# A change to a kernel

A Trainium2 kernel in raw Bass for eight cores. Each change is traced through the code before it is run; then its result is given, and at the end why.

## The inputs

From the reference program:

~~~python
D_MODEL = 1024
BATCH = 16
SEQ = 2048
DEPTH = 2
GRID_W = 64
CTX_LEN = 256
N_EVEN = (DEPTH + 1) // 2
N_ODD = DEPTH // 2
A_WIDTH = D_MODEL // 2
DIFF_HEADS = 4
DIFF_DH = 64
DIFF_VDIM = 2 * DIFF_DH
DIFF_QK = DIFF_HEADS * 2 * DIFF_DH
B_WIDTH = DIFF_HEADS * DIFF_VDIM
EVEN_IN = 3 * A_WIDTH + 2 * DIFF_QK + B_WIDTH
EVEN_MIX = A_WIDTH + B_WIDTH
C_WIDTH = D_MODEL // 2
C_GROUPS = 4
C_GROUP_DIM = C_WIDTH // C_GROUPS
NA_HEADS = 8
NA_DH = 64
D_WIDTH = NA_HEADS * NA_DH
ODD_IN = C_WIDTH + 3 * D_WIDTH
ODD_MIX = C_WIDTH + D_WIDTH
NA_KR_MAX = 8
NA_KC = 16
D_FF = 2816
N_EXPERTS = 8
TOP_K = 2
D_FF_EXPERT = 3584
ROPE_THETA = 10000.0
LN_EPS = 1e-5
RMS_EPS = 1e-5
Q_BLOCK = 128
NEG_INF = -1e30
DEEPNORM_ALPHA = (2 * DEPTH) ** 0.25
DEEPNORM_BETA = (8 * DEPTH) ** -0.25
kernel_name = 'hybrid_diffusion_conv_diffattn_fnet_natten_moe'
def setup_inputs(seed: int = 0) -> dict:
    key = jax.random.key(seed)
    ks = jax.random.split(key, 32)
    d = D_MODEL
    beta = DEEPNORM_BETA
    def nrm(k, shape, scale):
        return jax.random.normal(k, shape, jnp.float32) * scale
    return {
        'x': nrm(ks[0], (BATCH, SEQ, d), 1.0),
        'c': nrm(ks[1], (BATCH, d), 1.0),
        'ctx': nrm(ks[2], (BATCH, CTX_LEN, d), 1.0),
        'c_ctx': nrm(ks[3], (d,), 1.0),
        'w_mod': nrm(ks[4], (DEPTH, d, 6 * d), d ** -0.5),
        'b_mod': nrm(ks[5], (DEPTH, 6 * d), 0.02),
        'ln_g': 1.0 + nrm(ks[6], (DEPTH, 2, d), 0.02),
        'ln_b': nrm(ks[7], (DEPTH, 2, d), 0.02),
        'e_w_in': nrm(ks[8], (N_EVEN, d, EVEN_IN), d ** -0.5),
        'e_conv': nrm(ks[9], (N_EVEN, 3, A_WIDTH), 3 ** -0.5),
        'e_lam_q1': nrm(ks[10], (N_EVEN, DIFF_DH), 0.1),
        'e_lam_k1': nrm(ks[11], (N_EVEN, DIFF_DH), 0.1),
        'e_lam_q2': nrm(ks[12], (N_EVEN, DIFF_DH), 0.1),
        'e_lam_k2': nrm(ks[13], (N_EVEN, DIFF_DH), 0.1),
        'e_subln_g': 1.0 + nrm(ks[14], (N_EVEN, DIFF_VDIM), 0.02),
        'e_w_o': nrm(ks[15], (N_EVEN, EVEN_MIX, d), beta * EVEN_MIX ** -0.5),
        'e_ffn_gate': nrm(ks[16], (N_EVEN, d, D_FF), d ** -0.5),
        'e_ffn_up': nrm(ks[17], (N_EVEN, d, D_FF), d ** -0.5),
        'e_ffn_down': nrm(ks[18], (N_EVEN, D_FF, d), beta * D_FF ** -0.5),
        'o_w_in': nrm(ks[19], (N_ODD, d, ODD_IN), d ** -0.5),
        'o_rpb': nrm(ks[20], (N_ODD, NA_HEADS, 2 * NA_KR_MAX - 1, 2 * NA_KC - 1), 0.1),
        'o_w_o': nrm(ks[21], (N_ODD, ODD_MIX, d), beta * ODD_MIX ** -0.5),
        'o_router': nrm(ks[22], (N_ODD, d, N_EXPERTS), d ** -0.5),
        'o_exp_gate': nrm(ks[23], (N_ODD, N_EXPERTS, d, D_FF_EXPERT), d ** -0.5),
        'o_exp_up': nrm(ks[24], (N_ODD, N_EXPERTS, d, D_FF_EXPERT), d ** -0.5),
        'o_exp_down': nrm(ks[25], (N_ODD, N_EXPERTS, D_FF_EXPERT, d), beta * D_FF_EXPERT ** -0.5),
    }
~~~

## The kernel

This version passes the check below. Parts that the changes do not touch are left out, as marked.

~~~python
import contextlib
import itertools
import math
import numpy as np
import ml_dtypes
import concourse.bass as bass
import concourse.mybir as mybir
from concourse.ap import AP
from concourse.bass_utils import run_bass_kernel_spmd
F32 = mybir.dt.float32
BF16 = mybir.dt.bfloat16
I32 = mybir.dt.int32
# ... lines 13 to 17 left out
D = 1024
L = 2048
LC = 256
TT = L + LC
NT = TT // 128
DEPTH = 2
ALPHA = (2 * DEPTH) ** 0.25
LN_EPS = 1e-5
# ... lines 26 to 28 left out
N_EXP = 8
D_FFE = 3584
GRID_W = 64
CHE = D_FFE // 128
NGRP = CHE // 4
TM = 512
MAXROW = 4096 + TM
class Sched:
# ... lines 37 to 39 left out
        self.ops = []
        self._stack = []
    def op(self, eng, fn, reads=(), writes=(), tile=None, alts=None):
        self.ops.append(dict(eng=eng, fn=fn, reads=tuple(reads), writes=tuple(writes),
                             dma=False, semkey=None, barrier=False, tile=tile, alts=alts))
    def dma(self, queue, fn, reads=(), writes=(), semkey=None, free=False, tile=None, pace=None):
        assert semkey is not None
        self.ops.append(dict(eng=queue, fn=fn, reads=tuple(reads), writes=tuple(writes),
                             dma=True, semkey=semkey, barrier=False, free=free, tile=tile, alts=(fn, fn), pace=pace))
    def capture(self):
        self._stack.append(self.ops)
        self.ops = []
    def end_capture(self):
        c = self.ops
        self.ops = self._stack.pop()
        return c
    def extend_interleaved(self, lists):
        n = max(len(l) for l in lists)
        for i in range(n):
            for l in lists:
                if i < len(l):
                    self.ops.append(l[i])
    def barrier(self, fn):
        self.ops.append(dict(eng="dve", fn=fn, reads=(), writes=(), dma=False, semkey=None,
                             barrier=True))
    def run(self):
        nc = self.nc
        ops = self.ops
# ... lines 68 to 147 left out
                key = ("dma", o["semkey"])
# ... lines 149 to 154 left out
        before = {}
# ... lines 156 to 166 left out
        waited = {e: {} for e in self.ENGS}
# ... lines 168 to 176 left out
                if key[0] == "dma" and issued.get(key, 0) > val and not (o["dma"] and ("dma", o["semkey"]) == key):
                    print("SCHED WARNING: partial DMA-sem wait", key, val, issued[key], "op", i, o["eng"])
            if o["dma"]:
                issued[("dma", o["semkey"])] = sig[i][1]
# ... lines 181 to 187 left out
        with contextlib.ExitStack() as st:
# ... lines 189 to 194 left out
            def make(engname):
                def emit(eng, items, mode):
                    for (i, wl) in items:
                        for key, val in wl:
                            eng.wait_ge(sems[key], val)
                        o = ops[i]
                        fn = o["fn"] if mode == 3 else (o["alts"][mode - 1] if mode else None)
                        s = sig[i]
                        if fn is None and s is None:
                            continue
                        inst = fn(eng) if fn is not None else eng.nop()
                        if s is not None:
                            assert inst is not None, "op %d returned no instruction" % i
                            inst.then_inc(sems[s[0]], s[2])
                def bulk(eng, items, tile):
                    pre = dict(before[tile])
                    for _, wl in items:
                        for key, val in wl:
                            if key[0] == "dma" and sigop[(key, val)] < first[tile]:
                                pre[key] = max(val, pre.get(key, 0))
                    for key, val in pre.items():
                        eng.wait_ge(sems[key], val)
                    ns = sum(1 for i, _ in items if sig[i] is not None)
                    if ns:
                        self.tick(engname, eng).then_inc(sems[("eng", engname)], ns)
                    post = {}
                    for _, wl in items:
                        for key, val in wl:
                            post[key] = max(val, post.get(key, 0))
                    for key, val in post.items():
                        if val > pre.get(key, 0) and key != ("eng", engname):
                            eng.wait_ge(sems[key], val)
                def body(eng):
                    for n_, (tile, grp) in enumerate(itertools.groupby(streams[engname], key=lambda x: ops[x[0]].get("tile"))):
                        items = list(grp)
                        if tile is None:
                            emit(eng, items, 3)
                            continue
                        with eng.register("md_%s_%d" % (engname, n_)) as r:
                            eng.reg_load(r, self.mode_ap(tile))
                            with eng.If_eq(r, 3):
                                emit(eng, items, 3)
                            with eng.Else():
                                with eng.If_eq(r, 2):
                                    emit(eng, items, 2)
                                with eng.Else():
                                    with eng.If_eq(r, 1):
                                        emit(eng, items, 1)
                                    with eng.Else():
                                        if engname == "sp":
                                            emit(eng, items, 0)
                                        else:
                                            bulk(eng, items, tile)
                return body
            block.tensor(make("pe"))
            block.scalar(make("act"))
            block.vector(make("dve"))
            block.gpsimd(make("pool"))
            block.sync(make("sp"))
def host_consts():
# ... lines 255 to 258 left out
    row = (t // GRID_W).astype(np.float32)
# ... lines 260 to 297 left out
def flat_ap(t, offset, dims):
    return AP(t, offset, [list(d) for d in dims])
class K:
    def __init__(self, NB=2, stop=None, dumps=()):
        self.NB = NB
        self.R = NB + 1
# ... lines 304 to 307 left out
        self.S = Sched(nc)
        self.T = {}
        T = self.T
        T["x"] = nc.dram_tensor("x", [NB, L, D], F32, kind="ExternalInput")
        T["c"] = nc.dram_tensor("c", [NB, D], F32, kind="ExternalInput")
        T["ctx"] = nc.dram_tensor("ctx", [NB, LC, D], F32, kind="ExternalInput")
# ... lines 314 to 320 left out
        T["hs"] = nc.dram_tensor("hs", [N_EXP * MAXROW * D * 2], U8, kind="Internal")
# ... lines 322 to 334 left out
        T["modv"] = nc.dram_tensor("modv", [2, self.R, 6144], F32, kind="Internal")
        T["xres"] = nc.dram_tensor("xres", [NB, TT, D], F32, kind="Internal")
# ... lines 337 to 344 left out
    def view(self, off, shape, dt):
        esz = 4 if dt == F32 else 2
        nel = int(np.prod(shape))
        nb = nel * esz
        assert off % 4 == 0 and off + nb <= self.ARENA_BYTES, (off, nb, self.ARENA_BYTES)
        a = self.arena[:, off // 2: (off + nb) // 2]
        if dt == F32:
            a = a.bitcast(F32)
        if len(shape) == 2:
            a = a.rearrange("p (a b) -> p a b", a=shape[0])
        elif len(shape) == 3:
            a = a.rearrange("p (a b c) -> p a b c", a=shape[0], b=shape[1])
        return a
# ... lines 358 to 365 left out
    def phase_barrier(self):
        bt = self.bar_tile
        self.S.barrier(lambda e: e.memset(bt[:, 0:1], 0.0))
    def build(self):
        nc = self.nc
        S = self.S
        self.final_reads = []
        with contextlib.ExitStack() as st:
            self.hfm = st.enter_context(nc.sbuf_tensor("hfm", [128, 8, TT], BF16))
# ... lines 375 to 381 left out
            NG = self.NB * 4
# ... lines 383 to 393 left out
            self.rslot = st.enter_context(nc.sbuf_tensor("rslot", [128, NG, 8], U32))
            self.rp = st.enter_context(nc.sbuf_tensor("rp", [128, NG, 2, 4], F32))
            self.mtf = st.enter_context(nc.sbuf_tensor("mtf", [128, 8, 32], F32))
            self.mtg = st.enter_context(nc.sbuf_tensor("mtg", [128, 4, 32], F32))
            self.mti = st.enter_context(nc.sbuf_tensor("mti", [128, 16, 32], I32))
            self.rpadu = st.enter_context(nc.sbuf_tensor("rpadu", [128, 4, 8], U32))
            self.zt = st.enter_context(nc.sbuf_tensor("zt", [128, 1024], BF16))
# ... lines 401 to 406 left out
            S.dma("sp", lambda e: e.dma_start(out=self.ident[:], in_=T["ident"].ap()), writes=["ident"], semkey="c_ident")
            S.dma("sp", lambda e: e.dma_start(out=self.ones[:], in_=T["ones"].ap()), writes=["ones"], semkey="c_ones")
            S.dma("sp", lambda e: e.dma_start(out=self.trist[:], in_=T["trist"].ap()), writes=["trist"], semkey="c_trist")
# ... lines 410 to 434 left out
    def mod_list(self, i, ngs, offs, obm, omo, bank):
        S, T, R = self.S, self.T, self.R
        ps = self.psum
        nw = len(offs)
        wm = [self.view(o, (8, 512), F32) for o in offs]
# ... lines 440 to 446 left out
            S.dma("sp", lambda e: e.dma_start(out=wm[k], in_=wsrc), writes=[("wm", k)], semkey=("wm", k))
# ... lines 448 to 450 left out
                  writes=[("bmod", k)], semkey=("bmod", k))
        def group(n):
# ... lines 453 to 467 left out
            S.dma("sp", lambda e: e.dma_start(out=T["modv"].ap()[i][:, ng * 512:(ng + 1) * 512], in_=mo[0:R, :]),
                  reads=[("mo", k2)], writes=[("modv", i, ng)], semkey=("modv", k2))
# ... lines 470 to 481 left out
    def phase_mod(self):
        S, T, R, NB = self.S, self.T, self.R, self.NB
        self.phase_barrier()
        cT = self.view(0, (8, R), F32)
        scT = self.scT
        for r in range(R):
            if r < NB:
                src = flat_ap(T["c"], r * D, [[1, 128], [128, 8], [1, 1]])
            else:
                src = flat_ap(T["c_ctx"], 0, [[1, 128], [128, 8], [1, 1]])
            S.dma("sp", lambda e, src=src, r=r: e.dma_start(out=cT[:, :, r:r + 1], in_=src,
                                                          allow_slow_non_contiguous=True),
# ... lines 494 to 500 stand in the diff
        for n_, nm in enumerate(("e_lam_q1", "e_lam_k1", "e_lam_q2", "e_lam_k2")):
# ... lines 502 to 519 left out
        S.dma("sp", lambda e: e.dma_start(out=sm[:, 10:11], in_=flat_ap(T["e_subln_g"], 0, [[1, 128], [1, 1]])),
# ... lines 521 to 528 stand in the diff
        src = flat_ap(T["modv"], (layer * self.R + row) * 6144 + j * 1024, [[0, 128], [1, 1024]])
        self.S.dma("sp", lambda e: e.dma_start(out=slot_ap, in_=src), reads=[("modv", layer, 2 * j), ("modv", layer, 2 * j + 1)],
                   writes=[key], semkey=key)
    def bc_load_ln(self, slot_ap, key, name, layer, s):
        T = self.T
        src = flat_ap(T[name], (layer * 2 + s) * 1024, [[0, 128], [1, 1024]])
        self.S.dma("sp", lambda e: e.dma_start(out=slot_ap, in_=src), writes=[key], semkey=key)
    def modulate_transpose(self, xt, xkey, sc, sckey, sh, shkey, tmp, tmpkey, hb, hbkey, t, banks, h32=None, h32key=None):
        S = self.S
        ps = self.psum
# ... lines 539 to 547 left out
        for half in range(2):
# ... lines 549 to 563 left out
        S = self.S
# ... lines 565 to 569 left out
        ec = self.epsc(LN_EPS)
# ... lines 571 to 579 left out
    def epsc(self, val):
        if not hasattr(self, "_eps"):
            self._eps = {}
        if val not in self._eps:
            col = 16 + len(self._eps)
            ap = self.small[:, col:col + 1]
            self.S.op("dve", lambda e: e.memset(ap, float(val)), writes=[("epsc", col)])
            self._eps[val] = (ap, ("epsc", col))
        return self._eps[val][0]
# ... lines 589 to 592 left out
A_SCR = 36864
# ... lines 594 to 597 left out
A_WB = 126976
# ... lines 599 to 601 left out
    self.bc = [self.view(A_BC + i * 4096, (1024,), F32) for i in range(6)]
    self.work = [self.view(A_WORK + i * 4096, (1024,), F32) for i in range(6)]
    self.hb = [self.view(A_HB + i * 2048, (1024,), BF16) for i in range(2)]
K.common_views = _k_common_views
def _tile_src(self, b, t):
    T = self.T
# ... lines 608 to 610 left out
K.tile_src = _tile_src
# ... lines 612 to 614 left out
    mv = self.small[:, base + 12:base + 16]
    return st, mv
K.stats_views = _stats_views
def _tm_tile(self, b, layer, t, mode, wr_b=None, wo=None):
    S, T = self.S, self.T
    ps = self.psum
    r = t % 2
    X, Y, W = self.work[r], self.work[2 + r], self.work[4 + r]
    kX, kY, kW = ("wX", r), ("wY", r), ("wW", r)
# ... lines 624 to 626 left out
    bc = self.bc
    if mode == "s1" or (mode == "s3" and layer == 0):
        src, rk = self.tile_src(b, t), []
    else:
        src, rk = T["xres"].ap()[b, t * 128:(t + 1) * 128, :], [("xres", b, t)]
    S.dma("sp", lambda e: e.dma_start(out=X, in_=src), reads=rk, writes=[kX], semkey=kX)
# ... lines 633 to 656 left out
        st_, mv = self.stats_views(r)
# ... lines 658 to 661 left out
        ec = self.epsc(LN_EPS)
# ... lines 663 to 679 left out
                  reads=[kY], writes=[("xres", b, t)], semkey=("xres_st", r))
# ... lines 681 to 686 left out
    for half in range(2):
        bank = min(2 * r + half, 2) if (mode == "s3" and layer == 0) else 2 * r + half
        def tr(e, half=half, bank=bank):
# ... lines 690 to 699 left out
K.tm_tile = _tm_tile
def _tm_phase(self, b, layer, mode, wr_b=None, wo=None):
    S = self.S
    kinds = ("ctx", "lat") if (layer == 0) else ("lat",)
    for kind in kinds:
        row = self.NB if kind == "ctx" else b
        tiles = list(range(0, 2)) if kind == "ctx" else list(range(2, NT))
# ... lines 707 to 718 left out
        for i in range(0, len(tiles), 2):
            lists = []
# ... lines 721 to 728 left out
                self.route_group(b, i // 4)
# ... lines 730 to 746 stand in the diff
    S = self.S
# ... lines 748 to 759 left out
K.load_wst = _load_wst
def _precast(self, n):
    S, T = self.S, self.T
# ... lines 763 to 779 left out
K.precast = _precast
def _proj_fm(self, wst, wkeys, t0, size, bank):
    ps = self.psum
# ... lines 783 to 788 left out
K.proj_fm = _proj_fm
def _rsqrt_act(self, out, in_, scale, epsval, rkeys, wkey, tmp, tmpkey):
    S = self.S
    ec = self.epsc(epsval)
# ... lines 793 to 795 left out
K.rsqrt_act = _rsqrt_act
def _merge_lists(self, lists):
    tot = [len(l) for l in lists]
    pos = [0] * len(lists)
# ... lines 800 to 812 left out
K.merge_lists = _merge_lists
# ... lines 814 to 820 left out
    S, T = self.S, self.T
    ps = self.psum
# ... lines 823 to 848 left out
    S.dma("sp", lambda e: e.dma_start(out=ropec, in_=T["ropec"].ap()), writes=["ropec"], semkey="ropec")
    S.dma("sp", lambda e: e.dma_start(out=ropes, in_=T["ropes"].ap()), writes=["ropes"], semkey="ropes")
# ... lines 851 to 891 left out
        l0 = t0 - 256
        co, si = ropec[:, l0:l0 + 512], ropes[:, l0:l0 + 512]
# ... lines 894 to 935 left out
        b1 = c_bank()
# ... lines 937 to 968 left out
K.l0_proj = _l0_proj
NZD = 9
NET = 12
def _l0_attn(self, b):
    S, T = self.S, self.T
    ps = self.psum
# ... lines 975 to 989 left out
    lt = take(2048, (512,), F32)
# ... lines 991 to 1119 left out
    for n in range(NI):
# ... lines 1121 to 1123 left out
        if n in starts:
            si = starts.index(n)
            if si == 17:
# ... lines 1127 to 1132 stand in the diff
            elif si < 18:
                self.precast(1)
        rest(n)
    self.dump("mixattn_b%d" % b, mix[:, 4:8, :], (128, 4, TT), BF16, [("mixa", hd, ti) for hd in range(4) for ti in range(5)])
K.l0_attn = _l0_attn
K.s2_l0 = _s2_l0
# ... lines 1139 to 1141 left out
K.wo_view = _wo_view
def _wo_prefetch(self, b, layer):
    S, T = self.S, self.T
    wo = self.wo_view(layer)
    wname = "e_w_o" if layer == 0 else "o_w_o"
    S.dma("pool", lambda e: e.dma_start(out=wo[:, :, :], in_=T[wname].ap()[0].rearrange("(k p) n -> p k n", p=128)),
          writes=[("wo", b, layer)], semkey="wo", free=True, pace="pe")
K.wo_prefetch = _wo_prefetch
def _s3(self, b, layer):
    S, T = self.S, self.T
    ps = self.psum
    self.phase_barrier()
    self.common_views()
    mix = self.mix
    wo = self.wo_view(layer)
# ... lines 1157 to 1162 stand in the diff
        N = [bc[3], bc[4]]
        idf = self.view(A_HB, (128,), F32)
        fo = A_HB + 512
        fm = [self.view(fo + i * 32, (8,), F32) for i in range(10)]
        fg, fb = fm[0], fm[1]
    else:
        N = [self.view(63488 + i * 4096, (1024,), F32) for i in range(2)]
        W = [self.view(122880 + i * 4096, (1024,), F32) for i in range(2)]
# ... lines 1171 to 1173 left out
        self.hb8 = [self.view(A_SCR + 10240 + i * 2048, (1024,), BF16) for i in range(8)]
    def xload(i):
# ... lines 1176 to 1178 left out
        if layer == 0:
            src, rk = self.tile_src(b, t), []
        else:
            src, rk = T["xres"].ap()[b, t * 128:(t + 1) * 128, :], [("xres", b, t)]
        S.dma("sp", lambda e: e.dma_start(out=X[i % 3], in_=src), reads=rk, writes=[("tX", i % 3)], semkey=("tX", i % 3))
# ... lines 1184 to 1191 left out
    if layer == 0:
        for k_, (nm, off, rk) in enumerate((("ln_g", 0, []), ("ln_b", 0, []),
                                            ("modv", self.NB * 6144 + 4096, [("modv", 0, 8), ("modv", 0, 9)]), ("modv", self.NB * 6144 + 3072, [("modv", 0, 6), ("modv", 0, 7)]),
# ... lines 1195 to 1201 stand in the diff
            S.op("dve", lambda e, sc=sc, Bk=Bk: e.tensor_tensor(out=Bk, in0=fb, in1=sc, op=ALU.mult), reads=[("fm", 1), ("fm", 2 + 2 * kd)], writes=[("fm", 7 + 2 * kd)])
            S.op("dve", lambda e, sh=sh, Bk=Bk: e.tensor_tensor(out=Bk, in0=Bk, in1=sh, op=ALU.add), reads=[("fm", 7 + 2 * kd), ("fm", 3 + 2 * kd)], writes=[("fm", 7 + 2 * kd)])
# ... lines 1204 to 1208 left out
    def mmA(i):
        t = tiles[i]
        for n_ in range(2):
# ... lines 1212 to 1215 left out
                return ins
# ... lines 1217 to 1223 stand in the diff
            S.op("dve", lambda e, n_=n_, bank=bank: e.tensor_tensor(out=y[:, n_ * 512:(n_ + 1) * 512], in0=ps[:, bank, :], in1=g[:, n_ * 512:(n_ + 1) * 512], op=ALU.mult),
                 reads=[("ps", bank), kg], writes=[kY])
        S.op("dve", lambda e: e.scalar_tensor_tensor(out=y, in0=X[i % 3], scalar=ALPHA, in1=y, op0=ALU.mult, op1=ALU.add),
             reads=[("tX", i % 3), kY], writes=[kY])
        st_, mv = self.stats_views(i % 2)
        sk = ("lnstats", i % 2)
        for hf in range(2):
            S.op("dve", lambda e, hf=hf: e.bn_stats(out=st_[:, hf, :], in_=y[:, hf * 512:(hf + 1) * 512]), reads=[kY], writes=[(sk, hf)])
        S.op("dve", lambda e: e.bn_aggr(out=mv[:, 0:2], in_=st_[:, :, :]), reads=[(sk, 0), (sk, 1)], writes=[(sk, "mv")])
    def actA(i):
        st_, mv = self.stats_views(i % 2)
        sk = ("lnstats", i % 2)
        ec = self.epsc(LN_EPS)
        S.op("act", lambda e: e.activation(out=mv[:, 2:3], in_=mv[:, 1:2], func=AF.Ln, bias=ec, scale=1.0),
             reads=[(sk, "mv"), self.eps_key(LN_EPS)], writes=[(sk, "ln")])
        S.op("act", lambda e: e.activation(out=mv[:, 3:4], in_=mv[:, 2:3], func=AF.Exp, scale=-0.5), reads=[(sk, "ln")], writes=[(sk, "rstd")])
# ... lines 1240 to 1246 stand in the diff
        S.op("act", lambda e: e.activation(out=N[i % 2], in_=y, func=AF.Identity, bias=nmr, scale=mv[:, 3:4]),
# ... lines 1248 to 1258 stand in the diff
            S.op("dve", lambda e: e.tensor_tensor(out=w, in0=w, in1=bc[4], op=ALU.add), reads=[kW, ("bc", 4)], writes=[kW])
    def tr(i):
        src, ks = (N[i % 2], ("tN", i % 2)) if layer == 0 else (W[i % 2], ("tW", i % 2))
        for half in range(2):
# ... lines 1263 to 1271 left out
        for half in range(2):
# ... lines 1273 to 1289 left out
    def logits(i):
        lt = tiles[i] - 2
# ... lines 1292 to 1295 left out
        S.op("pe", mm, reads=[("thT", i % 2, 0), ("thT", i % 2, 1), "wr32"], writes=[("ps", 3)])
# ... lines 1297 to 1302 stand in the diff
        if ok(s_ - 1):
# ... lines 1304 to 1324 left out
        if ok(s_):
# ... lines 1326 to 1338 stand in the diff
    if layer == 0:
        self.dump("hfm2_l%d_b%d" % (layer, b), self.hfm[:, :, :], (128, 8, TT), BF16, self.hfm_keys(0, TT))
K.s3 = _s3
def _router_tile(self, h32, hkey, wr_b, lt, junk, junkkey, r):
    S = self.S
    ps = self.psum
# ... lines 1345 to 1349 left out
    for half in range(2):
        bank = 4 + 2 * r + half
        def trl(e, half=half, bank=bank):
# ... lines 1353 to 1362 left out
        n_ = 0
# ... lines 1364 to 1370 left out
K.router_tile = _router_tile
def _bcast_last(ap, n):
    return ap.unsqueeze(2).to_broadcast([ap.shape[0], ap.shape[1], n])
def _moe_init(self):
    S = self.S
    S.op("dve", lambda e: e.memset(self.rmask[:, :, :], 1.0), writes=["rmask"])
    S.op("dve", lambda e: e.memset(self.rmask[:, :, 0:1], 0.0), reads=["rmask"], writes=["rmask"])
    for e_ in range(N_EXP):
        S.op("dve", lambda e, e_=e_: e.memset(self.ebase[:, e_:e_ + 1], float(e_ * MAXROW)), writes=[("ebase", e_)])
    S.op("dve", lambda e: e.tensor_copy(out=self.rpos[:, :], in_=self.ebase[:, :]),
         reads=[("ebase", e_) for e_ in range(N_EXP)], writes=["rpos"])
# ... lines 1382 to 1389 stand in the diff
    S.op("dve", lambda e: e.tensor_scalar(out=pf, in0=self.rpos[:, :], scalar1=ps[:, 4, 0:1], scalar2=None, op0=ALU.add),
         reads=["rpos", ("ps", 4)], writes=["rpad"])
# ... lines 1392 to 1397 stand in the diff
            S.dma("pool", lambda e, j=j, e_=e_: e.indirect_dma_start(
                T["hs"].ap().bitcast(BF16).rearrange("(r d) -> r d", d=D), bass.IndirectOffsetOnAxis(ap=pu[:, j, e_:e_ + 1], axis=0), self.zt[:, :], None),
# ... lines 1400 to 1405 stand in the diff
    ps = self.psum
    G = b * 4 + g
# ... lines 1408 to 1437 left out
    tot, inc, pos = self.rtot, self.rinc, self.rpos
# ... lines 1439 to 1449 left out
    S.op("dve", lambda e: e.tensor_tensor(out=inc[:, :, :], in0=oh[:, :, :, :].rearrange("p k t e -> p (k t) e"),
# ... lines 1451 to 1462 stand in the diff
    f, g_, ti = self.mtf, self.mtg, self.mti
# ... lines 1464 to 1480 left out
    ex, rw = g_[:, 1, :], g_[:, 2, :]
# ... lines 1482 to 1501 left out
    def emit(slot, src, srck, mul, add):
# ... lines 1503 to 1512 stand in the diff
    S.op("dve", lambda e: e.tensor_scalar(out=zz, in0=zz, scalar1=self.rpos[:, 7:8], scalar2=None, op0=ALU.mult), reads=["mzz", "rpos"], writes=["mzz"])
# ... lines 1514 to 1519 stand in the diff
# ... lines 1520 to 1528 left out
    for e_ in range(N_EXP):
# ... lines 1530 to 1535 left out
def _moe(self):
    S, T = self.S, self.T
# ... lines 1538 to 1544 stand in the diff
    hid = self.view(o, (CHE, 512), BF16)
# ... lines 1546 to 1568 left out
    hsk = [("hs", G, k, t) for G in range(self.NB * 4) for k in range(2) for t in range(4)]
    def loads_g(i, gr):
        w = wg[(i * NGRP + gr) % 3]
        S.dma("sp", lambda e: dyn(e, 1 + gr, i, T["wgub"], 128 * 16384, lambda a: e.dma_start(
            out=w.rearrange("p a b c -> p (a b c)").bitcast(U8), in_=a.rearrange("(p f) -> p f", p=128))),
              tile=i, reads=[("mtt", 1 + gr), ("mtt", 15)] + pck, writes=[("mwg", (i * NGRP + gr) % 3)], semkey=("mwg", (i * NGRP + gr) % 3))
    def loads_d(i, n_):
        S.dma("sp", lambda e: dyn(e, 8 + n_, i, T["wdnb"], 128 * CHE * 1024, lambda a: e.dma_start(
            out=wd[n_].rearrange("p a b -> p (a b)").bitcast(U8), in_=a.rearrange("(p f) -> p f", p=128))),
              tile=i, reads=[("mtt", 8 + n_), ("mtt", 15)] + pck, writes=[("mwd", n_)], semkey=("mwd", n_))
# ... lines 1579 to 1585 stand in the diff
            for s_ in range(4):
# ... lines 1587 to 1642 left out
        S.op("dve", lambda e, s_=s_: e.memset(yo[s_], 0.0), writes=[("myo", s_, 0), ("myo", s_, 1)])
# ... lines 1644 to 1649 stand in the diff
    loads_d(0, 1)
# ... lines 1651 to 1666 left out
def _combine(self):
    S, T = self.S, self.T
    self.phase_barrier()
    NBUF = 6
# ... lines 1671 to 1675 left out
    bufs = []
# ... lines 1677 to 1683 left out
    tiles = [(b, lt) for b in range(self.NB) for lt in range(16)]
    mvs = [self.mtf[:, i:i + 1, :].rearrange("p a b -> p (a b)") for i in range(NBUF)]
    def loads(n):
        b, lt = tiles[n]
        r = n % NBUF
        X, Y1, Y2, Z = bufs[r]
        G, t4 = b * 4 + lt // 4, lt % 4
        S.dma("sp", lambda e: e.dma_start(out=X, in_=T["xres"].ap()[b, 256 + lt * 128:256 + (lt + 1) * 128, :]), writes=[("cX", r)], semkey=("cX", r))
        for k, Y in ((0, Y1), (1, Y2)):
# ... lines 1693 to 1707 stand in the diff
        S.op("dve", lambda e: e.scalar_tensor_tensor(out=Z, in0=X, scalar=ALPHA, in1=Z, op0=ALU.mult, op1=ALU.add),
             reads=[("cX", r), ("cZ", r)], writes=[("cZ", r)])
# ... lines 1710 to 1740 stand in the diff
    S, T = self.S, self.T
    ps = self.psum
    self.phase_barrier()
# ... lines 1744 to 1753 left out
    X = [take(4096, (1024,), F32) for _ in range(2)]
    Y = [take(4096, (1024,), F32) for _ in range(2)]
    W = [take(4096, (1024,), F32) for _ in range(2)]
# ... lines 1757 to 1759 left out
    NG = NCF // 2
# ... lines 1761 to 1855 left out
    for ti, (t0, size) in enumerate(TOK_TILES):
        bo = 2 if ti == 0 else 5
        for c in range(NCF):
# ... lines 1859 to 1870 left out
            if c % 2 == 1:
# ... lines 1872 to 1877 stand in the diff
                bank = 4 + n_
# ... lines 1879 to 1888 left out
            if s_ == size // 128 - 1:
# ... lines 1890 to 1896 stand in the diff
K.ffn_l0 = _ffn_l0
def _precast_ffn(self, n):
    S, T = self.S, self.T
    for _ in range(n):
# ... lines 1901 to 1904 left out
        if i < NCF // 2:
            S.dma("pool", lambda e, i=i: e.dma_start(out=T["wfgub"].ap()[i].rearrange("p (a b) -> (p a) b", b=2048),
                                                     in_=T["wfgu"].ap()[i].rearrange("p (a b) -> (p a) b", b=2048)),
                  writes=[("wfgub", i)], semkey="pf", free=True, pace="pe")
        else:
            q = i - NCF // 2
            S.dma("pool", lambda e, q=q: e.dma_start(out=T["wfdb"].ap()[q].rearrange("p (a b) -> (p a) b", b=1408),
                                                     in_=T["wfd"].ap()[q].rearrange("p (a b) -> (p a) b", b=1408)),
                  writes=[("wfdb", q)], semkey="pf", free=True, pace="pe")
# ... lines 1914 to 2121 left out
    def mul(n):
        u = units[n]
        if u["ra"] is None:
            return
        es = n % 4
        tb = u["j"] % 2
        rows = list(range(u["ra"], u["ra"] + u["nr"]))
        segs = []
        for kind, sel in (("F", [r for r in rows if r < 4]), ("I", [r for r in rows if 4 <= r <= 28]), ("F", [r for r in rows if r > 28])):
            if sel:
                segs.append((kind, sel[0], len(sel)))
        for kind, r0, nr in segs:
            c0 = (r0 - u["ra"]) * 64
            uu = r0 - 2 * u["kb"]
            tab, off = (TF[tb], (uu + 6) * 64) if kind == "F" else (TI[tb], (uu + 3) * 64)
            assert off >= 0 and off + nr * 64 <= (896 if kind == "F" else 576)
            S.op("dve", lambda e, c0=c0, nr=nr, tab=tab, off=off: e.tensor_tensor(
                out=E[es][:, :, c0:c0 + nr * 64], in0=E[es][:, :, c0:c0 + nr * 64], in1=tab[:, :, off:off + nr * 64], op=ALU.mult),
                reads=[("E", es), ("T" + kind, tb)], writes=[("E", es)])
# ... lines 2141 to 2251 left out
~~~

## The check

Each version is built for the chip and then run in the instruction-level simulator with its race detector on. The run must end, and the outputs must be finite and agree with the reference within bounds. A version can fail by a data race, a semaphore race, a deadlock, NaN or inf, wrong values, a read of memory that it has not written, or a refusal by the build. The simulator fills memory that was never written with NaN and refuses most reads of bytes that still belong to an earlier tile. The race detector takes semaphore waits and drains, with what follows from them, as order. Queue order serves between TensorE's matmuls and transposes, except in the row-tile case below; on another engine it does not order a compute instruction's write after an earlier compute instruction's read, whatever the distance. It also counts as data races, when nothing orders them, two engines on one PSUM bank and 32-partition quadrant, reads included; two matmuls from different row tiles of one tiling mode into one bank and quadrant; and two Pool instructions in which different Q7 cores both read or both write the same 16 partitions, the cores being counted from each operand's start partition. A wait on an engine's compute instruction covers its earlier compute instructions. Most reads of SBUF or PSUM bytes last written under another tensor's name are refused, padding included.

## Change 1, to the kernel above

~~~diff
--- before.py
+++ after.py
@@ -494,7 +494,7 @@
                   writes=[("cT", r)], semkey="cT")
         S.op("act", lambda e: e.activation(out=scT[:, :, :], in_=cT[:, :, :], func=AF.Silu),
              reads=[("cT", r) for r in range(R)], writes=["scT"])
-        ml = self.mod_list(0, [0, 1, 2, 3], [4096 + j * 16384 for j in range(4)], 69632, 73728, 7)
+        ml = self.mod_list(0, list(range(12)), [4096 + j * 16384 for j in range(4)], 69632, 143360, 7)
         S.ops.extend(ml[0])
         sm = self.small
         lq = self.view(1024, (4, 64), F32)
@@ -521,8 +521,9 @@
               writes=["gsc0"], semkey="gsc0")
         S.op("dve", lambda e: e.tensor_scalar(out=sm[:, 9:10], in0=sm[:, 10:11], scalar1=1.0 - LAM_INIT0, scalar2=None, op0=ALU.mult),
              reads=["gsc0"], writes=["gsc"])
-        for l in ml[1:]:
+        for l in ml[1:5]:
             S.ops.extend(l)
+        self.ml = ml[5:]
         self.dump("small", sm[:, :], (128, 64), F32, ["gsc", "neglam"])
     def bc_load(self, slot_ap, key, layer, row, j):
         T = self.T
@@ -730,17 +731,17 @@
 K.tm_phase = _tm_phase
 def _s1(self, b):
     S = self.S
-    self.phase_barrier()
+    if b > 0:
+        if self.stop and self.stop.startswith("l0"):
+            self.phase_barrier()
+            self.common_views()
+            self.tm_phase(b, 0, "s1")
+        return
     self.common_views()
-    if b > 0:
-        self.tm_phase(b, 0, "s1")
-        return
     S.capture()
     self.tm_phase(b, 0, "s1")
     main = S.end_capture()
-    mods = self.mod_list(0, list(range(4, 12)), [j * 16384 for j in range(4)], 65536, 69632, 7)
-    S.ops.extend(mods[0])
-    self.merge_lists([[[o] for o in main], mods[1:]])
+    self.merge_lists([[[o] for o in main], self.ml])
 K.s1 = _s1
 TOK_TILES = [(0, 256)] + [(256 + i * 512, 512) for i in range(4)]
 def _load_wst(self, dst, dkey, wap, col0, ncols=128, swap=False):
@@ -1127,6 +1128,7 @@
                 self.wo_prefetch(b, 0)
             if b == 0:
                 if si < 8:
+                    self.zero_first(si)
                     self.precast_ffn(2)
                 elif si % 2 == 0:
                     self.precast(1)
@@ -1157,6 +1159,11 @@
     bc = self.bc
     X = [self.work[i] for i in range(3)]
     Y = [self.work[3 + i] for i in range(3)]
+    if layer == 0:
+        Y += [self.view(143360 + i * 4096, (1024,), F32) for i in range(3)]
+    elif b == 1:
+        Y += [self.view(131584 + i * 4096, (1024,), F32) for i in range(2)]
+    NY = len(Y)
     tiles = list(range(0 if layer == 0 else 2, NT))
     NTL = len(tiles)
     if layer == 0:
@@ -1195,7 +1202,7 @@
                                             ("modv", b * 6144 + 4096, [("modv", 0, 8), ("modv", 0, 9)]), ("modv", b * 6144 + 3072, [("modv", 0, 6), ("modv", 0, 7)]))):
             S.dma("sp", lambda e, k_=k_, nm=nm, off=off: e.dma_start(out=fm[k_].unsqueeze(2), in_=flat_ap(T[nm], off, [[1, 128], [128, 8], [1, 1]]),
                                                                     allow_slow_non_contiguous=True),
-                  reads=rk, writes=[("fm", k_)], semkey=("fm", k_))
+                  reads=rk, writes=[("fm", k_)], semkey=("cout", k_))
         for kd in range(2):
             sc, sh, Gk, Bk = fm[2 + 2 * kd], fm[3 + 2 * kd], fm[6 + 2 * kd], fm[7 + 2 * kd]
             S.op("dve", lambda e, sc=sc, Gk=Gk: e.tensor_tensor(out=Gk, in0=fg, in1=sc, op=ALU.mult), reads=[("fm", 0), ("fm", 2 + 2 * kd)], writes=[("fm", 6 + 2 * kd)])
@@ -1217,7 +1224,7 @@
             S.op("pe", mmo, reads=[("wo", b, layer)], writes=[("ps", bank)])
     def dveA(i):
         t = tiles[i]
-        y, kY = Y[i % 3], ("tY", i % 3)
+        y, kY = Y[i % NY], ("tY", i % NY)
         g, kg = (bc[5], ("bc", 5)) if t < 2 else (bc[0], ("bc", 0))
         for n_ in range(2):
             bank = 4 + 2 * (i % 2) + n_
@@ -1240,7 +1247,7 @@
     def norm(i):
         st_, mv = self.stats_views(i % 2)
         sk = ("lnstats", i % 2)
-        y, kY = Y[i % 3], ("tY", i % 3)
+        y, kY = Y[i % NY], ("tY", i % NY)
         nmr = self.nmr[:, i % 2:i % 2 + 1]
         S.op("dve", lambda e: e.scalar_tensor_tensor(out=nmr, in0=mv[:, 0:1], scalar=-1.0, in1=mv[:, 3:4], op0=ALU.mult, op1=ALU.mult),
              reads=[(sk, "mv"), (sk, "rstd")], writes=[(sk, "nmr")])
@@ -1248,11 +1255,11 @@
              reads=[kY, (sk, "rstd"), (sk, "nmr")], writes=[("tN", i % 2)])
     def dveB(i):
         t = tiles[i]
-        y, kY, n, kN = Y[i % 3], ("tY", i % 3), N[i % 2], ("tN", i % 2)
+        y, kY, n, kN = Y[i % NY], ("tY", i % NY), N[i % 2], ("tN", i % 2)
         S.op("dve", lambda e: e.tensor_tensor(out=y, in0=n, in1=bc[1], op=ALU.mult), reads=[kN, ("bc", 1)], writes=[kY])
         S.op("dve", lambda e: e.tensor_tensor(out=y, in0=y, in1=bc[2], op=ALU.add), reads=[kY, ("bc", 2)], writes=[kY])
         S.dma("sp", lambda e: e.dma_start(out=T["xres"].ap()[b, t * 128:(t + 1) * 128, :], in_=y),
-              reads=[kY], writes=[("xres", b, t)], semkey=("xres_st", i % 3))
+              reads=[kY], writes=[("xres", b, t)], semkey=(("xres_st", i % NY) if i % NY < 3 else ("cX", i % NY)))
         if layer == 1:
             w, kW = W[i % 2], ("tW", i % 2)
             S.op("dve", lambda e: e.tensor_tensor(out=w, in0=y, in1=bc[3], op=ALU.mult), reads=[kY, ("bc", 3)], writes=[kW])
@@ -1297,6 +1304,32 @@
         S.op("dve", lambda e: e.tensor_copy(out=self.rlg[:, lt % 4, :], in_=ps[:, 3, 0:8]), reads=[("ps", 3)], writes=[("rlg", lt % 4)])
         if lt % 4 == 3:
             self.route_group(b, lt // 4)
+    merged = layer == 1 and b == 0 and self.NB > 1
+    if merged:
+        x1 = [self.view(131584 + i * 4096, (1024,), F32) for i in range(2)]
+        h1 = [self.view(161024 + i * 2048, (1024,), BF16) for i in range(2)]
+        c1 = [bc[5], self.view(156928, (1024,), F32)]
+    def s1_load(u):
+        if u in (0, 2):
+            row = self.NB if u == 0 else b + 1
+            for q, j in ((0, 1), (1, 0)):
+                src = flat_ap(T["modv"], row * 6144 + j * 1024, [[0, 128], [1, 1024]])
+                S.dma("sp", lambda e, q=q, src=src: e.dma_start(out=c1[q], in_=src), writes=[("b1", q)], semkey=("bmod", q))
+        S.dma("sp", lambda e: e.dma_start(out=x1[u % 2], in_=self.tile_src(b + 1, u)), writes=[("x1", u % 2)], semkey=("wm", u % 2))
+    def s1_dve(u):
+        xx, kx = x1[u % 2], ("x1", u % 2)
+        S.op("dve", lambda e: e.tensor_tensor(out=xx, in0=xx, in1=c1[0], op=ALU.mult), reads=[kx, ("b1", 0)], writes=[kx])
+        S.op("dve", lambda e: e.tensor_tensor(out=h1[u % 2], in0=xx, in1=c1[1], op=ALU.add), reads=[kx, ("b1", 1)], writes=[("h1", u % 2)])
+    def s1_tr(u):
+        for half in range(2):
+            def tr1(e, half=half):
+                for kk in range(4):
+                    k = half * 4 + kk
+                    ins = e.matmul(ps[:, 3, kk * 128:(kk + 1) * 128], h1[u % 2][:, k * 128:(k + 1) * 128], self.ident[:, :], start=True, stop=True)
+                return ins
+            S.op("pe", tr1, reads=[("h1", u % 2), "ident"], writes=[("ps", 3)])
+            S.op("act", lambda e, half=half: e.copy(out=self.hfm[:, half * 4:(half + 1) * 4, u * 128:(u + 1) * 128], in_=ps[:, 3, :].rearrange("p (a b) -> p a b", a=4)),
+                 reads=[("ps", 3)], writes=[("hfm", u, half)])
     def step(s_):
         def ok(i):
             return 0 <= i < NTL
@@ -1326,13 +1359,20 @@
             actA(s_)
             if (layer == 1 or b == 1) and s_ % 3 == 1:
                 self.precast(1)
+        if merged:
+            if s_ < NT:
+                s1_load(s_)
+            if 0 <= s_ - 1 < NT:
+                s1_dve(s_ - 1)
+            if 0 <= s_ - 2 < NT:
+                s1_tr(s_ - 2)
     if b == 0 and layer == 0:
         S.capture()
     for s_ in range(NTL + 4):
         step(s_)
     if b == 0 and layer == 0:
         main = S.end_capture()
-        mods = self.mod_list(1, list(range(12)), [A_SCR, A_WB, A_WB + 16384], (53248, 71680), 159744, 3)
+        mods = self.mod_list(1, list(range(12)), [A_SCR, A_WB], (53248, 71680), 159744, 3)
         S.ops.extend(mods[0])
         self.merge_lists([[[o] for o in main], mods[1:]])
     self.dump("xres_l%d_b%d" % (layer, b), T["xres"].ap()[b], (TT, D), F32, [("xres", b, t) for t in tiles])
@@ -1382,8 +1422,8 @@
     for i in range(32):
         S.op("dve", lambda e, i=i: e.memset(self.iot[:, i:i + 1], float(i)), writes=[("iot", i)])
     S.op("dve", lambda e: e.memset(self.zt[:, :], 0.0), writes=["zfill"])
-def _pad_rows(self):
-    S, T = self.S, self.T
+def _pad_index(self):
+    S = self.S
     ps = self.psum
     S.op("pe", lambda e: e.matmul(ps[:, 4, 0:1], self.trist[:, :], self.ones[:, 0:1], start=True, stop=True), reads=["trist", "ones"], writes=[("ps", 4)])
     pf = self.rtot[:, :, 0:1].rearrange("p a b -> p (a b)")
@@ -1392,6 +1432,10 @@
     pu = self.rpadu
     for j in range(4):
         S.op("dve", lambda e, j=j: e.tensor_scalar(out=pu[:, j, :], in0=pf, scalar1=float(j * 128), scalar2=None, op0=ALU.add), reads=["rpad"], writes=[("rpu", j)])
+K.pad_index = _pad_index
+def _pad_rows(self):
+    S, T = self.S, self.T
+    pu = self.rpadu
     self.padk = []
     for e_ in range(N_EXP):
         for j in range(4):
@@ -1400,6 +1444,12 @@
                 reads=[("rpu", j), "zfill"], writes=[("pad", e_, j)], semkey=("scat", e_ % 2, j))
             self.padk.append(("pad", e_, j))
 K.pad_rows = _pad_rows
+def _zero_first(self, q):
+    S, T = self.S, self.T
+    hz = flat_ap(T["hs"], q * MAXROW * D * 2, [[4 * 2 * D, 128], [2 * D, 4], [1, 2 * D]]).bitcast(BF16)
+    src = self.zt[:, :].unsqueeze(1).to_broadcast([128, 4, 1024])
+    S.dma("sp", lambda e: e.dma_start(out=hz, in_=src), reads=["zfill"], writes=[("hsz", q)], semkey="hsz", free=True, pace="pe")
+K.zero_first = _zero_first
 K.moe_init = _moe_init
 def _route_group(self, b, g):
     S, T = self.S, self.T
@@ -1451,12 +1501,13 @@
                                           in1=tot[:, :, :].rearrange("p e k -> p k e"), op=ALU.mult), reads=["rtot", ("roh", 0), ("roh", 1), "rinc"], writes=["rinc"])
     S.op("dve", lambda e: e.tensor_reduce(out=self.rslf[:, :], in_=inc[:, :, :], axis=AX.X, op=ALU.add), reads=["rinc"], writes=["rslf"])
     S.op("dve", lambda e: e.tensor_copy(out=self.rslot[:, G, :], in_=self.rslf[:, :]), reads=["rslf"], writes=[("rslot", G)])
+    hz = [("hsz", q) for q in range(N_EXP)] if G == 0 else []
     for k in range(2):
         for t in range(4):
             hb = self.hb8[(2 + g * 4 + t) % 8]
             S.dma("pool", lambda e, k=k, t=t, hb=hb: e.indirect_dma_start(
                 T["hs"].ap().bitcast(BF16).rearrange("(r d) -> r d", d=D), bass.IndirectOffsetOnAxis(ap=self.rslot[:, G, k * 4 + t:k * 4 + t + 1], axis=0), hb, None),
-                reads=[("hb8", (2 + g * 4 + t) % 8), ("rslot", G)], writes=[("hs", G, k, t)], semkey=("scat", G % 2, k * 4 + t))
+                reads=[("hb8", (2 + g * 4 + t) % 8), ("rslot", G)] + hz, writes=[("hs", G, k, t)], semkey=("scat", G % 2, k * 4 + t))
 K.route_group = _route_group
 def _moe_table(self):
     S = self.S
@@ -1503,10 +1554,6 @@
         S.op("dve", lambda e: e.tensor_scalar(out=v, in0=src, scalar1=float(mul), scalar2=float(add), op0=ALU.mult, op1=ALU.add),
              reads=[srck], writes=["mtv"])
         S.op("dve", lambda e: e.tensor_copy(out=ti[:, slot, :], in_=v), reads=["mtv"], writes=[("mtt", slot)])
-    for gr in range(NGRP):
-        emit(1 + gr, ex, "mex", NGRP * 128 * 16384, gr * 128 * 16384)
-    for n_ in range(2):
-        emit(8 + n_, ex, "mex", 2 * 128 * CHE * 1024, n_ * 128 * CHE * 1024)
     nz, zz = h_[:, 2, :], h_[:, 3, :]
     S.op("dve", lambda e: e.tensor_scalar(out=nz, in0=h_[:, 0, :], scalar1=1.0, scalar2=None, op0=ALU.min), reads=["mth"], writes=["mnz"])
     S.op("dve", lambda e: e.tensor_scalar(out=zz, in0=nz, scalar1=-1.0, scalar2=1.0, op0=ALU.mult, op1=ALU.add), reads=["mnz"], writes=["mzz"])
@@ -1514,6 +1561,11 @@
     S.op("dve", lambda e: e.tensor_tensor(out=rw, in0=rw, in1=nz, op=ALU.mult), reads=["mrw", "mnz"], writes=["mrw"])
     S.op("dve", lambda e: e.tensor_tensor(out=rw, in0=rw, in1=zz, op=ALU.add), reads=["mrw", "mzz"], writes=["mrw"])
     emit(10, rw, "mrw", D * 2, 0)
+    self.pad_index()
+    for gr in range(NGRP):
+        emit(1 + gr, ex, "mex", NGRP * 128 * 16384, gr * 128 * 16384)
+    for n_ in range(2):
+        emit(8 + n_, ex, "mex", 2 * 128 * CHE * 1024, n_ * 128 * CHE * 1024)
     dl = g_[:, 1, 8:16]
     S.op("dve", lambda e: e.tensor_tensor(out=dl, in0=end, in1=n, op=ALU.subtract), reads=["mt", "mex"] + [("mtt", 8 + n_) for n_ in range(2)], writes=["mdl"])
     S.op("dve", lambda e: e.scalar_tensor_tensor(out=dl, in0=dl, scalar=float(TM), in1=self.ebase[:, :], op0=ALU.mult, op1=ALU.subtract),
@@ -1538,7 +1590,6 @@
     ps = self.psum
     self.precast(10000)
     self.phase_barrier()
-    self.pad_rows()
     self.moe_table()
     NTM = self.NTM
     o = 0
@@ -1579,7 +1630,7 @@
     def load_h(i):
         S.dma("pool", lambda e: dyn(e, 10, i, T["hs"], TM * D * 2, lambda a: e.dma_start(
             out=hg[i % 2][:, :, :].bitcast(U8), in_=a.rearrange("(s p d) -> p s d", p=128, d=2 * D))),
-              reads=[("mtt", 10)] + hsk + self.padk, writes=[("mhg", i % 2)], semkey=("mhg", i % 2))
+              reads=[("mtt", 10)] + hsk + (self.padk if i else []), writes=[("mhg", i % 2)], semkey=("mhg", i % 2))
     def trans(i, k2, tile=None):
         bank = 6 + k2 % 2
         def tr(e):
@@ -1644,6 +1695,7 @@
     for eg in ("pe", "act", "dve", "sp"):
         S.op(eg, lambda e: e.nop(), reads=md)
     load_h(0)
+    self.pad_rows()
     for gr in range(3):
         loads_g(0, gr)
     loads_d(0, 0)
@@ -1693,15 +1745,22 @@
             S.dma("pool", lambda e, k=k, Y=Y: e.indirect_dma_start(
                 Y, None, T["ys"].ap()[:, :], bass.IndirectOffsetOnAxis(ap=self.rslot[:, G, k * 4 + t4:k * 4 + t4 + 1], axis=0)),
                 reads=[], writes=[("cY", k, r)], semkey=("cY", k, r))
-    def comp(n):
+    ec = self.epsc(LN_EPS)
+    def mulA(n):
         b, lt = tiles[n]
         r = n % NBUF
         X, Y1, Y2, Z = bufs[r]
         G, t4 = b * 4 + lt // 4, lt % 4
-        p1, p2 = self.rp[:, G, 0, t4:t4 + 1], self.rp[:, G, 1, t4:t4 + 1]
+        p1 = self.rp[:, G, 0, t4:t4 + 1]
+        S.op("act", lambda e: e.mul(out=Y1, in_=Y1, mul=p1), reads=[("cY", 0, r)], writes=[("cY", 0, r)])
+    def dveA(n):
+        b, lt = tiles[n]
+        r = n % NBUF
+        X, Y1, Y2, Z = bufs[r]
+        G, t4 = b * 4 + lt // 4, lt % 4
+        p2 = self.rp[:, G, 1, t4:t4 + 1]
         mv = mvs[r]
         st_ = mv[:, 0:12].rearrange("p (a b) -> p a b", a=2)
-        S.op("act", lambda e: e.mul(out=Y1, in_=Y1, mul=p1), reads=[("cY", 0, r)], writes=[("cY", 0, r)])
         S.op("dve", lambda e: e.scalar_tensor_tensor(out=Y2, in0=Y2, scalar=p2, in1=Y1, op0=ALU.mult, op1=ALU.add),
              reads=[("cY", 0, r), ("cY", 1, r)], writes=[("cY", 1, r)])
         S.op("dve", lambda e: e.tensor_tensor(out=Z, in0=Y2, in1=bcs[2 + b], op=ALU.mult), reads=[("cY", 1, r), ("cbc", 2 + b)], writes=[("cZ", r)])
@@ -1710,31 +1769,45 @@
         for hf in range(2):
             S.op("dve", lambda e, hf=hf: e.bn_stats(out=st_[:, hf, :], in_=Z[:, hf * 512:(hf + 1) * 512]), reads=[("cZ", r)], writes=[("cst", r, hf)])
         S.op("dve", lambda e: e.bn_aggr(out=mv[:, 12:14], in_=st_), reads=[("cst", r, 0), ("cst", r, 1)], writes=[("cmv", r)])
-        ec = self.epsc(LN_EPS)
+    def actA(n):
+        r = n % NBUF
+        mv = mvs[r]
         S.op("act", lambda e: e.activation(out=mv[:, 14:15], in_=mv[:, 13:14], func=AF.Ln, bias=ec, scale=1.0), reads=[("cmv", r)], writes=[("cln", r)])
         S.op("act", lambda e: e.activation(out=mv[:, 15:16], in_=mv[:, 14:15], func=AF.Exp, scale=-0.5), reads=[("cln", r)], writes=[("crs", r)])
+    def norm(n):
+        r = n % NBUF
+        Z = bufs[r][3]
+        mv = mvs[r]
         S.op("dve", lambda e: e.scalar_tensor_tensor(out=mv[:, 16:17], in0=mv[:, 12:13], scalar=-1.0, in1=mv[:, 15:16], op0=ALU.mult, op1=ALU.mult),
              reads=[("cmv", r), ("crs", r)], writes=[("cnm", r)])
         S.op("act", lambda e: e.activation(out=Z, in_=Z, func=AF.Identity, bias=mv[:, 16:17], scale=mv[:, 15:16]),
              reads=[("cZ", r), ("crs", r), ("cnm", r)], writes=[("cZ", r)])
+    def dveB(n):
+        b, lt = tiles[n]
+        r = n % NBUF
+        Z = bufs[r][3]
         S.op("dve", lambda e: e.tensor_tensor(out=Z, in0=Z, in1=bcs[0], op=ALU.mult), reads=[("cZ", r), ("cbc", 0)], writes=[("cZ", r)])
         S.op("dve", lambda e: e.tensor_tensor(out=Z, in0=Z, in1=bcs[1], op=ALU.add), reads=[("cZ", r), ("cbc", 1)], writes=[("cZ", r)])
         S.dma("sp", lambda e: e.dma_start(out=T["out"].ap()[b, lt * 128:(lt + 1) * 128, :], in_=Z), reads=[("cZ", r)], writes=[("out", b, lt)],
               semkey=("cout", r))
         self.final_reads.append(("out", b, lt))
     N = len(tiles)
-    for n in range(min(4, N)):
+    for n in range(4):
         loads(n)
-    for i in range(0, N, 2):
-        lists = []
-        for n in (i, i + 1):
-            S.capture()
-            comp(n)
-            lists.append(S.end_capture())
-        S.extend_interleaved(lists)
-        for n in (i + 4, i + 5):
-            if n < N:
-                loads(n)
+    mulA(0)
+    for n in range(N + 1):
+        if n >= 1:
+            norm(n - 1)
+        if n + 1 < N:
+            mulA(n + 1)
+        if n < N:
+            dveA(n)
+        if n >= 1:
+            dveB(n - 1)
+        if n < N:
+            actA(n)
+        if n + 4 < N:
+            loads(n + 4)
 K.combine = _combine
 NCF = D_FF // 128
 def _ffn_l0(self, b):
@@ -1872,6 +1945,7 @@
                 loads_g(gn + 4)
                 gn += 1
             advance(3.44 * size / 512)
+        self.precast(1 + b)
         for s_ in range(size // 128):
             t = t0 // 128 + s_
             for n_ in range(2):
@@ -1890,7 +1964,6 @@
                 for q in range(4):
                     loads_d(ti + 1, q)
             advance(9.46)
-        self.precast(1 + b)
     advance(1000.0)
     self.dump("xres5_b%d" % b, T["xres"].ap()[b], (TT, D), F32, [("xres", b, t) for t in range(2, NT)])
     self.dump("hfm5_b%d" % b, self.hfm[:, :, :], (128, 8, TT), BF16, self.hfm_keys(0, TT))
~~~

### Trace

1. Hunks in order.
- `phase_mod`: one `mod_list` for 12 groups, weights at 4096..69632, bias at 69632, staging at 143360, bank 7. `ml[1:5]` is emitted here and `ml[5:]` is kept.
- `_s1`: no barrier for b=0, and b>0 returns early.
- `_l0_attn`: `zero_first(si)` for si<8.
- `_s3`: more Y slots (143360.. in layer 0, 131584.. in layer 1 with b=1), semkeys "cout" and "cX", a merged s1 of sample b+1 (x1, h1, c1, PSUM bank 3, hfm), and one `wm` slot fewer.
- `_pad_rows` is split. `pad_index` moves into `moe_table`, and `pad_rows` follows `load_h(0)`.
- `_route_group`: G=0 waits on "hsz".
- `load_h(0)` drops padk.
- `_combine` becomes a software pipeline.
- `_ffn_l0`: `precast` moves earlier.

2. phase_mod and s1 space. The old s1 used 0..65536 for weights, 65536 for bias and 69632.. for staging beside `common_views`. The new weights end at 69632, the bias area lies between 69632 and the old staging's end at 73728, and staging is at 143360. bc, work and hb take 24576 + 24576 + 4096 = 53248 bytes, and 73728 + 53248 = 126976 = `A_WB`, which fits those views starting at 73728. Their constants are in omitted lines. On this layout nothing live meets.

3. Does removing the s1 barrier expose a read? `bc_load` reads `("modv", layer, 2*j)` and `2*j+1`. s1 needs j=0 and 1, so groups 0..3, and these are `ml[1:5]` if entry 0 holds the first loads as `S.ops.extend(ml[0])` suggests. cT and lq sit below 4096, which s1 does not rewrite. The keys carry the order.

4. zero_first. Offset `q * MAXROW * D * 2` with dims [8192,128],[2048,4],[1,2048] covers 512 rows of 2048 bytes, the first tile of expert q. The source is `zt` broadcast over 4, bf16 to bf16, which HWDGE may do. The eight DMAs share "hsz", but G=0 waits on all eight keys, hence the final count. Later scatters are on the same Pool stream, after that wait. The caller of `moe_init`, which writes "zfill", is not printed.

5. s3 layer 0. Extra Y is 143360..155648. The old third `wm` slot was 143360..159744 and is dropped from the list, and mo stays at 159744. For b=0 there is no overlap. The semkeys are `("cX", 3..5)` for stores and `("cout", k)` for fm. In `_combine` those names return only after a barrier.

6. s3 layer 1 merged addresses. N ends at 71680, W spans 122880..131072, x1 131584..139776, c1[1] 156928..161024, and h1 161024..165120. c1[0] is bc[5], which `dveA` uses only for t<2, while layer 1 tiles start at 2. `wo_view(1)` is not printed. Extra Y shares x1's bytes only for b=1, when `merged` is false.

7. Trip counts of the merged part. Layer 1 has NTL=16, so steps run 0..19. Loads cover u=0..17 at steps 0..17, `s1_dve` at 1..18, and `s1_tr` at 2..19. All 18 tiles of hfm are produced. Bank 3 is shared with the logits under key ("ps", 3), and each half is evacuated before the next writer.

8. Which modulation does each tile get? The reference order in `_tm_phase` is ctx tiles 0 and 1 with `row = self.NB`, and latent tiles 2..17 with row b. In the merged code `if u in (0, 2)` loads c1, with `row = self.NB if u == 0 else b + 1`, into one pair of buffers.
- Step 0: `s1_load(0)` fills c1 with row NB=2, and x1[0] with ctx tile 0.
- Step 1: `s1_load(1)` fills x1[1] with ctx tile 1. `s1_dve(0)` uses c1 = row 2, which is right.
- Step 2: `s1_load(2)` comes first. It rewrites ("b1", 0) and ("b1", 1) with row b+1 = 1, and x1[0] with latent tile 0. Then `s1_dve(1)` runs, reading `("b1", 0)` and `("b1", 1)`.
- Step 3: `s1_dve(2)` uses row 1, right.

Can `s1_dve(1)` still meet the old contents? It is appended after the DMA that writes those keys, so its read depends on that DMA. The DMA waits only for step 1's readers. Tile 1, context tokens 128..255 of sample 1, is therefore always scaled and shifted with the latent row of sample 1 instead of the c_ctx row. The access is fully ordered, so no race is reported; the number is simply wrong.

9. Does anything rewrite hfm tile 1 for b=1 afterwards? `_s1(1)` now returns at once, except for the stop/debug branch. So the layer 0 projection of sample 1 reads it. Row 2 and row 1 come from different condition vectors (c_ctx and c[1]), through w_mod of scale d**-0.5. Scale and shift therefore differ by amounts of order one half to one, not by rounding. The error enters 128 context rows: their keys and values, convolution input and mixer output in layer 0. Those keys are seen by every latent query of sample 1, and `_s3` layer 0 processes all 18 tiles, so the wrong context rows also go on toward layer 1. The router's top-2 can flip for latents near a tie. How layer 1 uses context and how wide the bounds are is not printed.

10. pad_index in `moe_table`. It writes `rtot` as "rpad", bank 4 and `rpadu`. "mex" is still read by emits 1..9 before `dl` overwrites g_[:,1,8:16], and `dl` reads ("mtt", 8) and ("mtt", 9). Whether omitted `moe_table` lines keep live values in `rtot` is not visible.

11. load_h(0) against pad_rows. `load_h(0)` reads 512 rows of hs with no pad key, then `pad_rows` scatters zeros from rpos on the same Pool queue. The Trainium skill's DMA page says issue order on a queue does not order two DMAs' completion, so nothing orders that read before the write. Do they touch the same bytes? If tile 0 is expert 0's, they do only when that expert holds fewer than 512 rows. The core has 4096 tokens × 2 = 8192 assignments, 1024 per expert on average. Overlap is possible on a skewed core but does not follow from the code. The zeros make the values agree either way, yet a detector would report it.

12. load_h(i≥1) still reads padk. Tile 0 has data or the pre-zeroed rows, so no unwritten read appears.

13. Combine. Order for n: norm(n-1), mulA(n+1), dveA(n), dveB(n-1), actA(n), loads(n+4). Slots go mod 6. loads(n+4) reuses the slot of n-2, whose dveB ran one trip earlier, and the store key guards Z. The last trip n=32 does norm(31) and dveB(31). `mulA(0)` precedes the loop. Complete.

14. Weighing. The c1 overwrite at step 2 happens on every schedule and gives finite wrong context rows for sample 1. The pad overlap depends on the data. The expected failure is a value mismatch on each core's second sample. What remains uncertain is whether the bounds are loose enough to hide it, and the possible race of step 11.

Verdict before the run: it gives wrong values (chance of passing: 17 in 100).

### Result

The version failed with a data race.

~~~text
RaceCondition: Single-core race (core 0)
WRITE(hs) without proper synchronization with prior op READ(hs) that updates s117 to 16, but this WRITE only waited on s117 >= 0. Both are SDMA packets (numbered per (queue, engine) ring, over the whole run, in the order their producers registered them): prior is packets on SWDGE queue 0 (qPoolDynamic) engines 0,1,2,3,4,5,6,7,8,9,10,11,12,13,14,15 (#199 on engine 0); current is packet #200 on SWDGE queue 0 (qPoolDynamic) engine 0: one is a single packet on engine 0 and the other is sprayed over several engines, of which that one is not known to move, alone, the bytes both touch, so no ring pos [cut]
Prior Instruction I-103574 :  PL DMACopy out=[dt.uint8@hfm_set+16384:[[36864, 128], [2048, 4], [1, 2048]], R64[Pool_bcreg0_lo:Pool_bcreg0_hi]] in=[dt.uint8@hs_set:R[Pool_dyn1][[2048, 128], [262144, 4], [1, 2048]], R64[Pool_bcreg0_lo:Pool_bcreg0_hi]] queue=qPoolDynamic mode=Copy oob_is_err=True cce_op=AluOpType.bypass single_packet=False ant_dge_precooked=False  update:S[s117]+=16
Current Instruction I-103577 :  PL DMACopy out=[dt.bfloat16@hs_set:[[1024, 36864], [1, 1024]]] in=[dt.bfloat16@zt_set:[[1024, 128], [1, 1024]], dt.uint32@rpadu_set:[[32, 128], [1, 1]], R[Pool_last_index]] queue=qPoolDynamic mode=Copy oob_is_err=True cce_op=AluOpType.bypass single_packet=False ant_dge_precooked=False  update:S[s100]+=16
~~~

## Trying a fix

Step 11 found it: prior I-103574 is `load_h(0)`, raising s117 to 16; current I-103577, a `pad_rows` scatter raising s100, waited for s117 >= 0. Every scatter needs the load's completion, key `("mhg", 0)`. Step 8's overwritten modulation rows hold too, and are cured by order.

~~~diff
--- before.py
+++ after.py
@@ -1361,8 +1361,8 @@
                 self.precast(1)
         if merged:
+            if 0 <= s_ - 1 < NT:
+                s1_dve(s_ - 1)
             if s_ < NT:
                 s1_load(s_)
-            if 0 <= s_ - 1 < NT:
-                s1_dve(s_ - 1)
             if 0 <= s_ - 2 < NT:
                 s1_tr(s_ - 2)
@@ -1442,5 +1442,5 @@
             S.dma("pool", lambda e, j=j, e_=e_: e.indirect_dma_start(
                 T["hs"].ap().bitcast(BF16).rearrange("(r d) -> r d", d=D), bass.IndirectOffsetOnAxis(ap=pu[:, j, e_:e_ + 1], axis=0), self.zt[:, :], None),
-                reads=[("rpu", j), "zfill"], writes=[("pad", e_, j)], semkey=("scat", e_ % 2, j))
+                reads=[("rpu", j), "zfill", ("mhg", 0)], writes=[("pad", e_, j)], semkey=("scat", e_ % 2, j))
             self.padk.append(("pad", e_, j))
 K.pad_rows = _pad_rows
~~~

The scatters now start after `load_h(0)` has finished reading, and `load_h(1)` still waits for them, so no wait cycle forms. With `s1_dve(1)` before `s1_load(2)`, context tile 1 keeps row 2, and the load waits for that reader. No buffer is added. The main risk is a later fault in `_combine` or in left-out lines of `moe_table`, hidden so far because the run stopped earlier. Chance of passing: 77 in 100.

The patched version passed the check.

The pass confirms that the added key `("mhg", 0)` closes the reported race and that the version's values are within bounds; it was not run on a chip. The patch cures the fault for the check. It gives up the overlap of `load_h(0)` with the pad scatters and keeps the rest of the change. The reordering of `s1_dve` and `s1_load` follows from the code, but no run tested it alone.

## Why change 1 failed

Within one ring, that is one queue of one DMA engine, a later packet's write comes after an earlier packet's read. Here both DMAs use one Pool queue, but the load is spread over 16 engines, and the Trainium skill's DMA page leaves DMAs on different engines unordered. The scatter therefore needs a wait for the load's full completion count. The scatter declares the whole `T["hs"]` view as its output, 8 × 4608 = 36864 rows, while the rows it writes are those its indices hold. Before the change `pad_rows` came first and every load read `self.padk`.

If tile 0 is the first tile of an expert, which rests on left-out lines of `moe_table`, any row that both touch lies past that expert's count and within its first 512 rows, where `zero_first` and the scatter both write zeros.

On a chip. Only the checker objects to this; by the code and the pages no harm to the result on a chip follows (not run).

The trace in hindsight. Step 11 found the exact pair and the missing order, then discounted it: "Overlap is possible on a skewed core but does not follow from the code". The scatter is indirect and its rows follow from the routed counts, but no wait orders it after the load for any count.

Step 14 ranked the value fault above it. Values are compared only when a run has ended, while a race stops the run inside `_moe`, so the race is met first.

Step 8's fault holds in the code, yet no run shows its effect, because the failing run stopped before any comparison and the patched version no longer has it. Step 7's counts (18 tiles, steps 0 to 19) recount correctly.

To carry over. When a load is moved ahead of an indirect scatter into the same DRAM tensor, look for a key that makes the scatter wait for the load. One queue orders the later write after the earlier read only within one engine's ring, not across engines. Probably equal-valued rows do not satisfy the race check.
